# A change to a kernel

A Trainium2 kernel in raw Bass. Each change is traced through the code before it is run; then its result is given, and at the end why.

## The inputs

From the reference program:

~~~python
D_MODEL = 1024
BATCH = 1
SEQ = 256
DEPTH = 2
N_MIXERS = 2
N_HEADS = 16
HEAD_DIM = D_MODEL // N_HEADS
BLOCK_Q = 128
POOL_WINDOWS = (2, 4, 8, 16)
N_POOL_GROUPS = len(POOL_WINDOWS)
POOL_GROUP = D_MODEL // N_POOL_GROUPS
D_FF = 2816
PLE_DIM = 256
EPS = 1e-6
CHUNK = 64
Q_BLOCK = 128
ROPE_THETA = 10000.0
LN_EPS = 1e-5
RMS_EPS = 1e-6
DN_ALPHA = (2 * DEPTH) ** 0.25
DN_BETA = (8 * DEPTH) ** -0.25
N_MLA = (DEPTH + 1) // 2
N_DSA = DEPTH // 2
MLA_HEADS = 8
MLA_NOPE = 128
MLA_ROPE = 64
MLA_V = 128
MLA_Q_RANK = 384
MLA_KV_RANK = 256
MLA_IN = MLA_Q_RANK + MLA_KV_RANK + MLA_ROPE
DSA_HEADS = 8
DSA_HEAD_DIM = D_MODEL // DSA_HEADS
IDX_HEADS = 8
IDX_DIM = 64
DSA_TOPK_MAX = 256
DSA_HD = DSA_HEADS * DSA_HEAD_DIM
DSA_IN = 3 * DSA_HD + IDX_HEADS * IDX_DIM + IDX_DIM + IDX_HEADS
PEER_HEADS = 8
PEER_NKEYS = 128
PEER_EXPERTS = PEER_NKEYS * PEER_NKEYS
PEER_QDIM = 256
PEER_TOPK = 16
PEER_TOK_BLOCK = 128
_drawn_inputs = setup_inputs
def setup_inputs(seed=0):
    out = dict(first_inputs(seed))
    for name, value in second_inputs(seed + 1).items():
        if name != "x":
            out[name + "_2"] = value
    return out
def setup_inputs(seed=0):
    import zlib
    import numpy as np
    out = dict(_drawn_inputs(seed))
    spreads = {}
    factors = {'q_norm': 3.008,
     'k_norm': 3.19,
     'norm_ple': 3.528,
     'mla_q_norm_2': 8.0,
     'mla_kv_norm_2': 8.0}
    for name, (base, spread) in spreads.items():
        noise = np.random.default_rng([zlib.crc32(name.encode()), seed]).standard_normal(out[name].shape)
        drawn = base * np.exp(spread * noise) if base else spread * noise
        out[name] = __import__('jax').numpy.asarray(drawn.astype(out[name].dtype))
    for name, factor in factors.items():
        out[name] = (out[name] * factor).astype(out[name].dtype)
    return out
~~~

## The kernel

This version passes the check below. Parts that the changes do not touch are left out, as marked.

~~~python
import numpy as np
from contextlib import ExitStack, contextmanager
import concourse.bass as bass
from concourse import mybir
F32 = mybir.dt.float32
F32R = mybir.dt.float32r
U32 = mybir.dt.uint32
ALU = mybir.AluOpType
ACT = mybir.ActivationFunctionType
AX_X = mybir.AxisListType.X
P = 128
D = 1024
# ... lines 13 to 25 left out
H2 = 8
IDX = 64
KEEP = min(256, T // 4)
NK = 128
# ... lines 30 to 50 left out
A_POOLC, A_SCALE = 10240, 12288
M_C, M_QR, M_ROT, M_QRT, M_KRD, M_KRT, M_RA, M_RB, M_SM, M_PT, M_ROPE = (
    0, 2048, 3072, 10240, 11264, 11520, 12288, 13312, 16384, 19456, 27136)
S_I, S_IROT, S_IT, S_KID, S_KIT, S_RA, S_RB, S_SM, S_PT, S_QROT, S_KROT, S_IDX, S_ROPE, S_RELU, S_W, S_SEL = (
    12288, 13568, 10240, 11264, 11520, 14592, 16640, 18688, 21760, 24832, 18688, 26880, 27648, 30720,
    31488, 32256)
E_Q, E_SK, E_S = 0, 4096, 28672
X_P0, X_P1, X_CA, X_CB, X_I1, X_I2, X_G = 0, 256, 512, 768, 1024, 1280, 1536
STICK_COLS, ROPE_COLS = PAIR + 2 * P, 768
def unit_plan():
    ffn = 3 * FC
    plan = []
    for i in range(DEPTH):
        plan += [("ffn", ffn)]
        plan += [("qkv", 3 * KD), ("wo", KD)] if i == 0 else [("pool", KD), ("grp", 2)]
        plan += [("ffn", ffn), ("gate", KD), ("ple", 3)]
    plan += [("mla_in", KD), ("mla_qr", 2), ("mla_qn", 3), ("mla_kn", 2), ("mla_v", 2), ("mla_o", KD)]
    plan += [("peer_q", 16), ("down", NK), ("up", NK)]
    plan += [("dsa_in", 4 * KD), ("dsa_o", KD)]
    plan += [("peer_q", 16), ("down", NK), ("up", NK)]
    return plan
SPREAD = 8
PAIRS = 3
POOL_HOT, ACT_HOT = 2, 2
TOPK_STEPS = 14
KEPT_MLA = 3 + 1 + 1
N_UNITS = sum(n for _, n in unit_plan()) + SPLIT
N_UNITS += N_UNITS % RAW
def unit_at(name, n):
    at = 0
    for part, count in unit_plan():
        if part == name:
            if n == 0:
                return at
            n -= 1
        at += count
    raise ValueError(name)
DOWN_1, UP_1 = unit_at("down", 1), unit_at("up", 1)
QUERY_1 = unit_at("peer_q", 1)
FFN_AT = [unit_at("ffn", n) for n in range(2 * DEPTH)]
FFN_HEAD, FFN_TURNS = 4, 3 * (FC - 2)
def source(u):
    for at in FFN_AT:
        if at + FFN_HEAD <= u < at + FFN_HEAD + FFN_TURNS:
            return u - 2 if (u - at - FFN_HEAD) % 3 == 2 else u + 1
    return u
RELAY_IN, RELAY_OUT = 6, 6
A_RELAY_IN, A_RELAY_OUT = 0, 6144
RELAY_PLAN = [2] + [2, 1] * 10 + [0]
PER_FFN = sum(RELAY_PLAN)
ITEMS = TB * H2
PICKS = ITEMS * K16
ROW_RING, DIAG_RING, GROUP = 9, 8, 2
COPIES_MLA, COPIES_UP = 16, 96
FIRST_SLOT, FIRST_PIECES, PAIRED = 1, (4, 3, 2), 35
def topk_plan():
    pieces = [(j, 0) for j in range(9)]
    for n in range(1, ITEMS):
        pieces += [(j, n) for j in range(3)]
        if n > 1:
            pieces += [(7, n - 1), (8, n - 1)]
        pieces += [(j, n) for j in range(3, 7)]
    pieces += [(7, ITEMS - 1), (8, ITEMS - 1)]
    plan = [[] for _ in range(FIRST_SLOT)]
    at = 0
    while at < len(pieces):
        u = len(plan) - FIRST_SLOT
        n = FIRST_PIECES[u] if u < len(FIRST_PIECES) else 2 if at < PAIRED else 1
        plan.append(pieces[at:at + n])
        at += n
    return plan + [[]] * (2 * H2 + NK - len(plan))
TOPK = topk_plan()
BEST_AT = [next(u for u in range(len(TOPK)) if (5, n) in TOPK[u]) for n in range(ITEMS)]
EXP_AT = {BEST_AT[n] + (1 if n else 2): n for n in range(ITEMS)}
SEARCHED = max(u for u in range(len(TOPK)) if TOPK[u])
GAINS_AT, FINISH_AT = SEARCHED + 1, SEARCHED + 5
GATE_RING = 4
SINGLES = 8
GROUPS = [range(p, p + GROUP) for p in range(0, PICKS - SINGLES, GROUP)] + [range(p, p + 1)
                                                                              for p in range(PICKS - SINGLES, PICKS)]
# ... lines 131 to 136 stand in the diff
    def value(self, sem):
        v = self.at.get(sem.name, 0)
        return v if self.i is None else v + self.step.get(sem.name, 0) * self.i
    def after(self, sem, n=1):
        self.at[sem.name] = self.at.get(sem.name, 0) + n
        return self.value(sem)
    skip = after
    @contextmanager
    def loop(self, turns, steps):
        base = dict(self.at)
        self.step = {s.name: n for s, n in steps}
        with self.eng.Fori(0, turns) as i:
            self.i = i
            yield i
        for name in set(self.at) | set(self.step):
            grew = self.at.get(name, 0) - base.get(name, 0)
            assert grew == self.step.get(name, 0), (name, grew, self.step.get(name, 0))
            self.at[name] = base.get(name, 0) + grew * turns
        self.i, self.step = None, {}
def program(nc, stream, x_in_dram, consts, stickc, poolc, scalec, ropec, lnc, subkeys, out):
    with ExitStack() as ctx:
        base = -(-nc.sbuf_base // 32) * 32
        hots_at = base + 4 * ARENA
        raw_at = hots_at + 4 * 2 * KD * T
        arena = ctx.enter_context(nc.sbuf_tensor("arena", [P, ARENA], F32))
        first_hot = ctx.enter_context(nc.sbuf_tensor("first_hot", [P, HOT, 4, NK], F32))
        second_hot = ctx.enter_context(nc.sbuf_tensor("second_hot", [P, HOT, 4, NK], F32))
        raw = ctx.enter_context(nc.sbuf_tensor("raw", [P, RAW, UNIT], F32))
        split_room = ctx.enter_context(nc.sbuf_tensor("split_room", [P, SPLIT, UNIT], F32))
        def in_place(name, shape, offset):
            return nc.alloc_sbuf_tensor_at(name, shape, F32R, offset=offset)
        act_both = in_place("act_both", [P, 2, KD, T], hots_at)
        act_hi, act_lo = act_both[:, 0], act_both[:, 1]
        w_lo = in_place("w_lo", [P, RAW, UNIT], raw_at)
        w_hi = in_place("w_hi", [P, SPLIT, UNIT], raw_at + 4 * RAW * UNIT)
        h_hi = in_place("h_hi", [P, 2, T], base + 4 * (A_FFN + 4 * T))
        h_lo = in_place("h_lo", [P, 2, T], base + 4 * (A_FFN + 6 * T))
        def sb(name, shape, dt=F32):
            return ctx.enter_context(nc.sbuf_tensor(name, shape, dt))
        def sem(name):
            return ctx.enter_context(nc.semaphore(name))
        x = sb("x", [P, TB, D])
        cst = sb("cst", [P, N_CONST])
        zero = sb("zero", [1, P], F32R)
        small = sb("small", [P, 96])
        stats = sb("stats", [P, 48])
        pad = sb("pad", [P, 2048])
        hot = sb("hot", [P, 4, T])
        rank = sb("rank", [P, 112])
        rank_u = sb("rank_u", [P, 80], U32)
        ps = ctx.enter_context(nc.psum_tensor("ps", [P, 8, 512], F32))
        landed = [sem(f"landed{s}") for s in range(RAW)]
        hi_done = sem("hi_done")
        lo_done = sem("lo_done")
        unit_used = sem("unit_used")
        x_in = [sem(f"x_in{b}") for b in range(TB)]
        consts_in, stick_in, pool_in, rope_in, ln_in, subkeys_in = (
            sem(n) for n in ("consts_in", "stick_in", "pool_in", "rope_in", "ln_in", "subkeys_in"))
        first_ln_in = sem("first_ln_in")
        act_step = sem("act_step")
        gate_ready = sem("gate_ready")
        roots_spread = sem("roots_spread")
        roots_kept = sem("roots_kept")
        half_roots = sem("half_roots")
        sigma_ready = sem("sigma_ready")
        dve_step = sem("dve_step")
        x_ready = sem("x_ready")
        stat_ready = sem("stat_ready")
        mean_ready = sem("mean_ready")
        part_done = sem("part_done")
        var_ready = sem("var_ready")
        rstd_ready = sem("rstd_ready")
        scale_ready = sem("scale_ready")
        rows_ready = sem("rows_ready")
        turned = sem("turned")
        turned_hi = sem("turned_hi")
        act_ready = sem("act_ready")
        turned_kept = sem("turned_kept")
        acc_kept = sem("acc_kept")
        low_kept = sem("low_kept")
# ... lines 217 to 241 left out
        work_kept = sem("work_kept")
# ... lines 243 to 332 left out
        def _(sp):
# ... lines 334 to 338 left out
            def feed(first, end):
                turns = (end - first) // RAW
                if turns:
                    with sp.Fori(0, turns) as i:
                        for u in range(first, first + RAW):
                            sp.wait_ge(unit_used, i * RAW + (u - RAW + 1))
                            sp.dma_start(raw[:, u % RAW, :], stream[i * RAW + source(u)]).then_inc(landed[u % RAW], 16)
                for u in range(first + RAW * turns, end):
                    sp.wait_ge(unit_used, u - RAW + 1)
# ... lines 348 to 356 left out
            for u in range(2 * H2):
                if u < RAW:
                    sp.wait_ge(unit_used, QUERY_1 + u - RAW + 1)
                elif u < QUERY_SLOTS:
                    sp.wait_ge(unit_used, QUERY_1)
                else:
                    sp.wait_ge(unit_used, QUERY_1 + u - QUERY_SLOTS + 1)
# ... lines 364 to 498 left out
        def _(act):
            t = Tally(act, {unit_used.name: -SPLIT})
# ... lines 501 to 504 left out
            def split(n=1):
                for _ in range(n):
                    u = units[0]
                    units[0] += 1
                    act.wait_ge(landed[u % RAW], t.after(landed[u % RAW], 16))
                    free = t.after(unit_used)
                    if u >= SPLIT:
                        act.wait_ge(unit_used, free)
                    act.activation(w_hi[:, u % SPLIT, :], raw[:, u % RAW, :], ACT.Copy).then_inc(hi_done, 1)
            def unit_steps(n):
                return [(landed[s], 16 * n // RAW) for s in range(RAW)] + [(unit_used, n)]
# ... lines 516 to 560 left out
            def product_done():
                act.wait_ge(unit_used, t.value(unit_used))
# ... lines 563 to 589 left out
            def ffn():
                def chunk(s, units_after=1, splits=3, spread_roots=False):
                    act.wait_ge(unit_used, t.value(unit_used) + units_after)
# ... lines 593 to 663 left out
            def keep_query(u, used):
                act.wait_ge(unit_used, used + u + 1)
# ... lines 666 to 745 left out
            for i in range(DEPTH):
# ... lines 747 to 762 left out
                                                 accum_out=small[:, 8 + 2 * c + b:9 + 2 * c + b])
                    ins.then_inc(stat_ready, 1)
                    for b in range(3):
                        act.wait_ge(turned, t.after(turned))
                        for k in range(2 * b, min(2 * b + 2, 5)):
                            ins = act.activation(act_hi[:, k, :], ps[:, 4 + b, (k % 2) * T:(k % 2) * T + T],
                                                 ACT.Copy, scale=cst[:, G_MLA + k:G_MLA + k + 1])
                        if b == 2:
                            ins = act.activation(area(M_KRT, T), ps[:, 6, T:2 * T], ACT.Copy)
                        ins.then_inc(turned_hi, 1)
                    split(2)
                    product_done()
                    for b in range(TB):
                        ins = act.activation(tok(M_QR, 512)[:, b, :], ps[:, b, :], ACT.Copy)
                    ins.then_inc(acc_kept, 1)
                    split(3)
                    product_done()
                    for b in range(4):
                        ins = act.activation(area(A_QT + 512 * b, 512), ps[:, 4 + b, :], ACT.Copy)
                    ins.then_inc(acc_kept, 1)
                    split(2)
                    product_done()
                    for b in range(4):
                        ins = act.activation(area(A_KT + 512 * b, 512), ps[:, b, :], ACT.Copy)
                    ins.then_inc(acc_kept, 1)
                    split(2)
                    keep_acc(v_tok, 1)
                    keep_turned(area(M_QRT, 1024), range(2))
                    attention(M_SM, M_PT)
                else:
                    relu = blk(S_RELU, 2, PAIR)
                    def relus(heads):
                        for h in heads:
                            act.wait_ge(i_done, t.after(i_done))
                            if h >= 2:
                                act.wait_ge(relu_used, t.after(relu_used))
                            act.activation(relu[:, h % 2, :], ps[:, 4 + h % 4, 0:PAIR],
                                           ACT.Relu).then_inc(relu_done, 1)
                    split(KD)
                    keep_acc(tok(S_I, 584), 0, 584)
                    split(4)
                    keep_turned(area(S_IT, 1024), range(2))
                    act.wait_ge(turned, t.after(turned))
                    act.activation(area(S_KIT, T), ps[:, 2, 0:T], ACT.Copy).then_inc(turned_kept, 1)
                    split(4)
                    keep_acc(q_tok, 1)
                    split(4)
                    relus(range(4))
                    split(2)
                    relus(range(4, H2))
                    t.skip(relu_used, 2)
                    split(2)
                    keep_acc(k_tok, 0)
                    split(KD)
                    keep_acc(v_tok, 1)
                    keep_turned(area(A_QT, 2048), range(4))
                    keep_turned(area(A_KT, 2048), range(4, 8))
                    attention(S_SM, S_PT)
                if i == 1:
                    split(KD - SPLIT)
                    layer_norm()
                    turned_whole(2 * i)
                    gathered()
                    layer_norm([1])
                    continue
                split(KD - 1)
                layer_norm()
                split()
                turned_ln(2 * i)
                used = t.value(unit_used)
                for u in range(2 * H2):
                    if u == 2:
                        keep_scores(0)
                    keep_query(u, used)
                    split()
                    if u % 2 == 0 and u > 2:
                        keep_scores(u // 2 - 1)
                    if u in EXP_AT:
                        exp_gates(EXP_AT[u], column(EXP_AT[u]))
                keep_scores(H2 - 1)
                for c in range(NK):
                    if c >= NK - ITEMS:
# ... lines 845 to 851 stand in the diff
                        act.dma_start(pad[:, :], lnc[0]).then_inc(first_ln_in, 16)
                    if u in EXP_AT:
                        exp_gates(EXP_AT[u], column(EXP_AT[u]))
                def chunk_high(c):
                    act.wait_ge(weighted, c + 1)
# ... lines 857 to 862 stand in the diff
                split(RING - 1)
                layer_norm()
                split()
        @block.vector
        def _(dve):
            t = Tally(dve)
            units = [0]
            relayed = [0]
            def step(ins):
                ins.then_inc(dve_step, 1)
                dve.wait_ge(dve_step, t.after(dve_step))
            def split(n=1):
                for _ in range(n):
                    u = units[0]
                    units[0] += 1
                    dve.wait_ge(hi_done, t.after(hi_done))
                    dve.tensor_tensor(w_lo[:, u % RAW, :], raw[:, u % RAW, :],
                                      w_hi[:, u % SPLIT, :].bitcast(F32), ALU.subtract).then_inc(lo_done, 1)
            def product_done(pending=0):
                dve.wait_ge(unit_used, t.at[hi_done.name] + pending - SPLIT)
            def inverse_root(b, squares, eps):
                dve.tensor_scalar(small[:, b:b + 1], squares, 1.0 / D, eps, ALU.mult,
                                  ALU.add).then_inc(var_ready, 1)
                dve.wait_ge(rstd_ready, t.after(rstd_ready))
            def turned_low(gain=None, at=4):
                for b in range(4):
                    dve.wait_ge(turned_hi, t.after(turned_hi))
                    if gain is None:
                        ins = dve.tensor_tensor(act_lo[:, 2 * b:2 * b + 2, :].rearrange("p k t -> p (k t)"),
                                                ps[:, at + b, :],
                                                act_hi[:, 2 * b:2 * b + 2, :].rearrange("p k t -> p (k t)").bitcast(F32),
                                                ALU.subtract)
                    else:
                        for k in (2 * b, 2 * b + 1):
                            ins = low_with_gain(k, ps[:, at + b, (k % 2) * T:(k % 2) * T + T], gain)
                    ins.then_inc(act_ready, 1)
            def low_with_gain(k, src, gain):
                return dve.scalar_tensor_tensor(act_lo[:, k, :], src, cst[:, gain + k:gain + k + 1],
                                                act_hi[:, k, :].bitcast(F32), ALU.mult, ALU.subtract)
            def turned_ln():
                for b in range(4):
                    dve.wait_ge(turned_hi, t.after(turned_hi))
                    dve.tensor_tensor(act_lo[:, 2 * b:2 * b + 2, :], xT[:, 2 * b:2 * b + 2, :],
                                      act_hi[:, 2 * b:2 * b + 2, :].bitcast(F32), ALU.subtract).then_inc(act_ready, 1)
            def variance(b):
                dve.wait_ge(stat_ready, t.after(stat_ready, HALVES))
                at = 8 + HALVES * b
                step(dve.tensor_tensor(small[:, at:at + 1], small[:, at:at + 1], small[:, at + 1:at + 2], ALU.add))
                dve.tensor_scalar(small[:, b:b + 1], small[:, at:at + 1], 1.0 / D, EPS, ALU.mult,
                                  ALU.add).then_inc(var_ready, 1)
            def early_norm(g, pending, first=False, at=4):
                if first:
                    dve.wait_ge(consts_in, 16)
                    split()
                turned_low(G_NORM + KD * g, at)
                split()
                for b in range(TB):
                    variance(b)
                split(pending - first - 1)
            def late_norm(g, pending):
                turned_low(G_NORM + KD * g)
                split(pending)
                for b in range(TB):
                    variance(b)
            def part(n, pending):
                if n < PARTS - 1:
                    dve.wait_ge(part_done, t.after(part_done))
                else:
                    product_done(pending)
                return n // HALVES, half(n % HALVES)
            def ffn():
                def relay(n):
                    dve.wait_ge(relay_in[n % RELAY_IN], 16 * (n // RELAY_IN + 1))
                    if n >= RELAY_OUT:
                        dve.wait_ge(relay_out[n % RELAY_OUT], 64 * (n // RELAY_OUT))
                    dve.transpose(area(A_RELAY_OUT + UNIT * (n % RELAY_OUT), UNIT)
                                  .rearrange("p (c k s) -> p c k s", c=4, k=KD),
                                  area(A_RELAY_IN + UNIT * (n % RELAY_IN), UNIT)
                                  .rearrange("p (k c r) -> p c k r", k=KD, c=4)).then_inc(relay_turned, 1)
                def relays(c):
# ... lines 943 to 1098 left out
            def finish_block(b, loaded, value):
                dve.wait_ge(loaded, value)
# ... lines 1101 to 1103 left out
            def finish_x():
                t.after(ln_in, 16)
                for b in range(TB):
                    finish_block(b, ln_in, t.value(ln_in))
# ... lines 1108 to 1143 left out
            for i in range(DEPTH):
# ... lines 1145 to 1354 left out
                def finish_and_merge(n):
                    finish_gates(n)
                    merge(n, 0)
                def merge_rest(n):
                    merge(n, 1)
                chain = [first8, first8_at, second8, second8_at, best8, best16, decode, finish_and_merge, merge_rest]
                def rows_gathered():
                    def weigh(g):
                        dve.wait_ge(gelu_done, g + 1)
                        c = slice(GROUPS[g][0], GROUPS[g][-1] + 1)
                        dve.tensor_tensor(weights[:, c], gelus[:, c], gates[:, c], ALU.mult).then_inc(weight_ready, 1)
                    x_rows = tok(E_XP, D)
                    def gain_and_root(b):
                        dve.wait_ge(mean_ready, t.after(mean_ready))
                        if b == 0:
                            dve.wait_ge(ln_in, t.after(ln_in, 16))
                        step(dve.scalar_tensor_tensor(x_rows[:, b, :], x[:, b, :], small[:, 12 + b:13 + b], ln_g,
                                                      ALU.add, ALU.mult))
                        dve.wait_ge(stat_ready, t.after(stat_ready))
                        dve.tensor_scalar(small[:, b:b + 1], small[:, 4 + b:5 + b], 1.0 / D, LN_EPS, ALU.mult,
                                          ALU.add).then_inc(var_ready, 1)
                    def leave(b):
                        dve.wait_ge(rstd_ready, t.after(rstd_ready))
                        for h in range(HALVES):
                            dve.scalar_tensor_tensor(x[:, b, half(h)], x_rows[:, b, half(h)], small[:, 16 + b:17 + b],
                                                     ln_b[:, half(h)], ALU.mult, ALU.add).then_inc(x_ready, 1)
                    def dot(p, b):
                        dve.wait_ge(row_in[p % ROW_RING], 16 * (p // ROW_RING + 1))
                        dve.scalar_tensor_tensor(
                            row[:, p % ROW_RING, 0:D], row[:, p % ROW_RING, 0:D], 1.0, x_rows[:, b, :], ALU.mult, ALU.mult,
                            accum_out=dots[:, p:p + 1]).then_inc(dot_done, 1)
                    for piece in chain[:7]:
                        piece(0)
                    finish_x()
                    dve.wait_ge(x_ready, PARTS * 4 * DEPTH + TB * 3)
                    for b in range(TB):
                        ins = dve.tensor_copy(x_rows[:, b, :].rearrange("p (a k s) -> p a k s", a=4, k=KD),
                                              x[:, b, :].rearrange("p (k a s) -> p a k s", k=KD, a=4))
                    step(ins)
                    for n in range(ITEMS):
                        for k in range(K16):
                            p = K16 * n + k
                            dot(p, n % 2)
                            if n == ITEMS - 1 and k == 4:
                                dve.wait_ge(up_used, K16 * (ITEMS - 1))
                                for h in range(HALVES):
                                    residual(0, h, half(h))
                                mean(0)
                            if n == ITEMS - 1 and k == 6:
                                gain_and_root(0)
                            if n == ITEMS - 1 and k == 12:
                                leave(0)
                            if k == 0:
                                finish_gates(n)
                            if n == 0 and k < 7:
                                chain[k](1)
                            elif n and k in (0, 2, 4) and n + 1 < ITEMS:
                                chain[4 + k // 2](n + 1)
                            elif k in (8, 10, 12, 14) and n + 2 < ITEMS:
                                chain[k // 2 - 4](n + 2)
                            if p < PICKS - SINGLES:
                                if p % GROUP == GROUP - 1 and p >= GROUP:
                                    weigh(p // GROUP - 1)
                            else:
                                g = PAIRED_GROUPS + p - (PICKS - SINGLES)
                                if g == PAIRED_GROUPS:
                                    weigh(g - 1)
                                weigh(g)
                    dve.wait_ge(part_done, t.after(part_done))
                    residual(1, 0, half(0))
                    dve.wait_ge(up_used, PICKS)
                    residual(1, 1, half(1))
                    mean(1)
                    gain_and_root(1)
                    leave(1)
                if i == 1:
                    rows_gathered()
                    continue
                dve.wait_ge(blanked, NK * NK * T // (P * 4 * T) * 16)
                step(dve.scalar_tensor_tensor(pad[:, X_P1:X_P1 + P], ident, 1.0, iota, ALU.mult, ALU.mult,
# ... lines 1435 to 1441 stand in the diff
                        finish_block(u - FINISH_AT, first_ln_in, 16)
                def weigh_chunk(c):
                    dve.wait_ge(work_kept, c + 1)
                    dve.wait_ge(gates_in[c % GATE_RING], 16 * (c // GATE_RING + 1))
                    dve.tensor_tensor(keep[:, c, :], keep[:, c, :], hot[:, c % GATE_RING, :],
                                      ALU.mult).then_inc(weighted, 1)
                def chunk_low(c):
                    dve.wait_ge(eh_hi, c + 1)
                    dve.tensor_tensor(act_lo[:, c % RING, :], keep[:, c, :], act_hi[:, c % RING, :].bitcast(F32),
                                      ALU.subtract).then_inc(eh_ready, 1)
                weigh_chunk(0)
# ... lines 1453 to 1458 stand in the diff
                    if c + RING + 2 < NK:
                        weigh_chunk(c + RING + 2)
                    chunk_low(c + RING)
                split(RING - 1)
                layer_norm()
        @block.tensor
        def _(pe):
            t = Tally(pe)
            units = [0]
            def unit():
                pe.wait_ge(lo_done, t.after(lo_done))
                units[0] += 1
                return units[0] - 1
            def mm3(dst, lhs, rhs, first, last, **kw):
                pe.matmul(dst, lhs[0], rhs[0], start=first, stop=False, **kw)
                pe.matmul(dst, lhs[0], rhs[1], start=False, stop=False, **kw)
                return pe.matmul(dst, lhs[1], rhs[0], start=False, stop=last, **kw)
            def w(s, lo, n):
                return w_hi[:, s % SPLIT, lo:lo + n], w_lo[:, s % RAW, lo:lo + n]
            def a(k, lo=0, n=T):
                return act_hi[:, k, lo:lo + n], act_lo[:, k, lo:lo + n]
            def rows(set_, n_units, n=D, fresh=True, at=0, then={}, by_part=False, late=()):
                for k in range(n_units):
                    if (fresh and k % 2 == 0) or k in late:
                        pe.wait_ge(act_ready, t.after(act_ready))
                    s = unit()
                    for b in range(TB):
                        lhs = a(at + k, P * b, P)
                        for lo in range(0, n, 512):
                            m = min(512, n - lo)
                            ins = mm3(ps[:, 4 * set_ + 2 * b + lo // 512, 0:m], lhs, w(s, lo, m), k == 0,
                                      k == n_units - 1)
                            if by_part and k == n_units - 1 and (b, lo) != (TB - 1, 512):
                                ins.then_inc(part_done, 1)
                    ins.then_inc(unit_used, 1)
                    if k in then:
                        then[k]()
            def turn(blocks, bank):
                for n, src in enumerate(blocks):
                    for b in range(TB):
                        ins = pe.transpose(ps[:, bank, T * n + P * b:T * n + P * b + P], src[:, b, :], ident)
                ins.then_inc(turned, 1)
            def turn_rows(src, banks):
                for n, bank in enumerate(banks):
                    turn([src[:, :, P * k:P * k + P] for k in (2 * n, 2 * n + 1)], bank)
            def turn_by_halves(src, ready=None, before=0, loaded=None, at=4):
                for b in range(TB):
                    if loaded is not None:
                        pe.wait_ge(loaded[b], 16)
                    for k in range(KD):
                        if ready is not None and k % (KD // HALVES) == 0:
                            pe.wait_ge(ready, before + HALVES * b + k // (KD // HALVES) + 1)
                        ins = pe.transpose(ps[:, at + k // 2, T * (k % 2) + P * b:T * (k % 2) + P * b + P],
                                           src[:, b, P * k:P * k + P], ident)
                        if b == TB - 1 and k % 2:
                            ins.then_inc(turned, 1)
            def norm(src=sq):
                turn_by_halves(src, rows_ready, t.value(rows_ready))
                t.skip(rows_ready, PARTS)
            def late_norm(changes, at=4):
                turn_by_halves(x, x_ready, PARTS * (changes - 1), at=at)
            def open_acc():
                for b in range(4):
                    pe.matmul(ps[:, b, :], zero[0:1, :], zero[0:1, :].unsqueeze(1).broadcast_to([1, 4, P]),
                              start=True, stop=False, skip_group_check=True)
            def ffn():
                def features(bank, fresh=False):
                    s = unit()
                    for k in range(KD):
                        if fresh and k % 2 == 0:
                            pe.wait_ge(act_ready, t.after(act_ready))
                        high, low = w(s, P * k, P)
                        pe.matmul(ps[:, bank, :], high, act_both[:, :, k, :], start=k == 0, stop=k == KD - 1,
                                  skip_group_check=True)
                        ins = pe.matmul(ps[:, bank, T:2 * T], low, act_hi[:, k, :], start=False, stop=k == KD - 1,
                                        skip_group_check=True)
                    return ins
                def gate_up(s, fresh=False):
                    features(4 + 2 * s, fresh).then_inc(unit_used, 1)
                    features(5 + 2 * s).then_inc(unit_used, 1)
                def down(s, last=False):
# ... lines 1540 to 1548 left out
                    ins.then_inc(unit_used, 1)
# ... lines 1550 to 1648 left out
            for i in range(DEPTH):
# ... lines 1650 to 1669 left out
                else:
# ... lines 1671 to 1691 left out
                    ins.then_inc(unit_used, 2)
# ... lines 1693 to 1706 left out
                ins.then_inc(unit_used, 3)
                pe.wait_ge(sigma_ready, t.after(sigma_ready, TB))
            t.skip(x_ready, PARTS * (4 * DEPTH - 1))
            for i in range(DEPTH):
# ... lines 1711 to 1715 left out
                if i == 0:
# ... lines 1717 to 1727 left out
                    ins.then_inc(unit_used, 1)
# ... lines 1729 to 1731 left out
                    ins.then_inc(unit_used, 1)
                    def head_features(first_bank, depth, at):
                        for n in range(H2 * depth):
                            if n % 8 == 0:
                                if n:
                                    ins.then_inc(unit_used, 1)
# ... lines 1738 to 1741 left out
                        ins.then_inc(unit_used, 1)
# ... lines 1743 to 1792 left out
                def expert_features(bank, fresh=False, then={}):
# ... lines 1794 to 1800 left out
                    ins.then_inc(unit_used, 1)
                def whole_features(u):
# ... lines 1803 to 1808 left out
                    ins.then_inc(unit_used, 1)
# ... lines 1810 to 1881 left out
                def expert_down(j, last=False):
# ... lines 1883 to 1890 left out
                    ins.then_inc(unit_used, 1)
# ... lines 1892 to 2027 left out
~~~

## The check

Each version is built for the chip and then run in the instruction-level simulator with its race detector on. The run must end, and the outputs must be finite and agree with the reference within bounds. A version can fail by a data race, a semaphore race, a deadlock, NaN or inf, wrong values, a read of memory that it has not written, or a refusal by the build. The simulator fills memory that was never written with NaN and refuses most reads of bytes that still belong to an earlier tile. The race detector takes semaphore waits and drains, with what follows from them, as order. Queue order serves between TensorE's matmuls and transposes, except in the row-tile case below; on another engine it does not order a compute instruction's write after an earlier compute instruction's read, whatever the distance. It also counts as data races, when nothing orders them, two engines on one PSUM bank and 32-partition quadrant, reads included; two matmuls from different row tiles of one tiling mode into one bank and quadrant; and two Pool instructions in which different Q7 cores both read or both write the same 16 partitions, the cores being counted from each operand's start partition. A wait on an engine's compute instruction covers its earlier compute instructions. Most reads of SBUF or PSUM bytes last written under another tensor's name are refused, padding included.

## Change 1, to the kernel above

~~~diff
--- before.py
+++ after.py
@@ -131,6 +131,7 @@
 PAIRED_GROUPS = (PICKS - SINGLES) // GROUP
 E_INDEX, E_DIAG, E_ROWS, E_XP = 6144, 6400, 7424, 25856
 Q_EARLY = 5
+HELD_SPLITS = 2
 class Tally:
     def __init__(self, eng, start=()):
         self.eng, self.at, self.step, self.i = eng, dict(start), {}, None
@@ -845,7 +846,8 @@
                         act.wait_ge(scores_taken, c - (NK - ITEMS) + 1)
                     act.wait_ge(unit_used, t.value(unit_used) + 1)
                     act.activation(keep[:, c, :], ps[:, 4 + c % 4, 0:T], ACT.Gelu).then_inc(work_kept, 1)
-                    split()
+                    if c < NK - HELD_SPLITS:
+                        split()
                     u = 2 * H2 + c
                     if u == GAINS_AT:
                         act.wait_ge(value_ready, ITEMS)
@@ -857,6 +859,8 @@
                     act.activation(act_hi[:, c % RING, :], keep[:, c, :], ACT.Copy).then_inc(eh_hi, 1)
                 for c in range(RING):
                     chunk_high(c)
+                    if c == 1:
+                        split(HELD_SPLITS)
                 for c in range(NK - RING):
                     split()
                     chunk_high(c + RING)
@@ -1435,7 +1439,8 @@
                                               accum_out=token[:, 0:1]))
                 step(dve.tensor_scalar(token[:, 1:2], token[:, 0:1], float(P), None, ALU.add))
                 for u in range(2 * H2 + NK):
-                    split()
+                    if u < 2 * H2 + NK - HELD_SPLITS:
+                        split()
                     for piece, n in TOPK[u]:
                         chain[piece](n)
                     if u in (FINISH_AT, FINISH_AT + 1):
@@ -1453,6 +1458,8 @@
                 weigh_chunk(1)
                 for c in range(RING):
                     chunk_low(c)
+                    if c == 1:
+                        split(HELD_SPLITS)
                     weigh_chunk(c + 2)
                 for c in range(NK - RING):
                     split()
~~~

### Trace

1. Hunks in order.
- H1: constant `HELD_SPLITS = 2`.
- H2: ScalarE skips `split()` at c = 126, 127 of the gelu loop; touches `landed`, `unit_used`, `hi_done`, `w_hi`, `raw`.
- H3: ScalarE issues `split(2)` after `chunk_high(1)`; touches `weighted`, `eh_hi`.
- H4: VectorE skips `split()` for the last two u (2·H2+NK = 144, so u = 142, 143); touches `hi_done`, `lo_done`, `w_lo`.
- H5: VectorE issues `split(2)` after `chunk_low(1)`; touches `eh_ready`.

2. Counts. Each engine drops two splits and adds two back, provided RING ≥ 2. RING is left out; `weigh_chunk(0)`, `weigh_chunk(1)` and `weigh_chunk(c + 2)` fit a ring of several slots. Unit numbers, `landed` targets and final totals are unchanged. The operands are the same SBUF tensors on the same engines.

3. Lookahead. ScalarE's tally starts `unit_used` at `-SPLIT`. After splitting unit u, `t.value(unit_used)` = u+1−SPLIT, and the split waits for that value. For i = 0: `split(KD - 1)` and `split()` leave the count SPLIT units into the query units, since `used = t.value(unit_used)` with `keep_query` waiting `used + u + 1` means `used` = Q, the first query unit. After 16 more splits the value is Q+16 = D0, the first down unit, with D0+SPLIT units split. In trip c the split is unit D0+SPLIT+c. Let U0 = D0+128. The held units are U0+SPLIT−2 and U0+SPLIT−1.

4. The gelu wait. `act.wait_ge(unit_used, t.value(unit_used) + 1)` reads the tally that `split()` advances through `free = t.after(unit_used)`. Does skipping a split weaken it?
- c = 0: value D0, waits D0+1, unit 0 done.
- c = 64: waits D0+65.
- c = 125: waits D0+126, then splits; value D0+126.
- c = 126: waits D0+127, correct; no split, value stays D0+126.
- c = 127: waits D0+127 again. Before the change this was D0+128.

D0+127 is reached when down unit 126 finishes. The gelu at c = 127 reads `ps[:, 4 + 127 % 4, 0:T]`, bank 7, whose matmuls belong to down unit 127 and are signalled by D0+128.

5. Does the other wait close it? `act.wait_ge(scores_taken, c - (NK - ITEMS) + 1)`: ITEMS = TB·8 = 16, so at c = 127 it waits for 16. Its incrementer is left out. The name and its position before the write of `keep[:, c, :]` suit a guard on the score area being overwritten. The search finishes at SEARCHED: 9 + 15·7 + 14·2 + 2 = 144 pieces; slots 1 to 3 take 9, thirteen paired slots reach 35, 109 singles follow, so the last is u = 125, and `FINISH_AT` = 130. At u = 130 VectorE has waited on `hi_done` only for the split of trip c = 114, which needs `unit_used` ≥ D0+115. No printed line links this semaphore to down unit 127.

6. Earlier ScalarE waits. The last split before trip 127 (c = 125) waits for D0+126. `value_ready` at `GAINS_AT` = 126 (c = 110) and the `exp_gates` waits fall earlier still. None reaches D0+128. So the ScalarE read of bank 7 has no order against TensorE's writes for unit 127. TensorE can start that unit as soon as unit 126 ends, as its split was done SPLIT trips earlier, so the two overlap. The Trainium skill, PSUM page, states that a TensorE write and a ScalarE read on one bank and quadrant collide whatever the columns. The matmul lines of `expert_features(bank, ...)` are left out; the bank and the per-unit increment follow from the passing wait.

7. Deadlock from the move? ScalarE: `chunk_high(0)`, `chunk_high(1)` wait `weighted` ≥ 1, 2. VectorE reaches `weigh_chunk(0)`, `weigh_chunk(1)` after u = 141's split, which needs the `hi_done` of trip c = 125, already issued. `chunk_low(0)`, `chunk_low(1)` need `eh_hi` ≥ 1, 2, given before ScalarE's held splits. Those splits wait `unit_used` ≥ U0−1 and U0, needing down unit 127, which is unit U0−1, split in trip 127−SPLIT, at most 125 when SPLIT ≥ 2. `early_norm` and `split(KD - SPLIT)` leave SPLIT's value unprinted. `chunk_high(2)` needs `weigh_chunk(2)`, issued after `chunk_low(0)`. VectorE's `split(2)` then finds `hi_done` available. No cycle.

8. `act_hi` slots. `chunk_high(0)` now runs with only D0+127 known directly. It waits on `weighted`, which follows `work_kept` c+1 and `gates_in`; neither printed wait covers down unit 127. If the down matmuls read `act_hi` as the transposed activations, the write to slot 0 is a second unordered pair, later than step 6. `chunk_low(0)` writing `act_lo` shares it.

9. Ranking. The gelu at c = 127 lacks order against unit 127's matmuls on every schedule, and the race detector should flag it at that read, before stale values reach `keep[:, 127, :]` or the output. The `act_hi` overwrite comes second. A data race on PSUM bank 7 is expected.

Verdict before the run: it fails with a data race (chance of passing: 4 in 100).

### Result

The version failed with a data race.

~~~text
PsumBankConflict: PSUM bank conflict (core 0): Activation READ(ps) and the earlier PE WRITE(ps) both use PSUM bank 7, partitions 0-31, and nothing orders them: the earlier instruction is PE instruction #8900 and engine Activation is only synchronized with PE instructions through #8894.
Prior Instruction I-19080 :  PE Matmult out=[dt.float32@ps_set+3584:[[4096, 128], [1, 256]]] in=[dt.float32r@act_both_49_set+256:[[4096, 128], [1, 256]], dt.float32r@w_lo_50_set+4224:[[6144, 128], [1, 128]]] start_tensor_calc=False stop_tensor_calc=False tile_size=(128, 128) tile_position=(0, 0) 
Current Instruction I-6076 : ACT Activation wait:S[unit_used]>=496 out=[dt.float32@arena_set+32512:[[32768, 128], [1, 256]]] in=[dt.float32@ps_set+3584:[[4096, 128], [1, 256]], 0, 1, 0] func=ActivationFunctionType.Gelu  update:S[work_kept]++1
~~~

## Trying a fix

Steps 4 to 6 found this fault. The Activation is the gelu at c = 127: its output offset 32512 is 127 · 256, its input offset 3584 is bank 7. Its wait, `unit_used` >= 496, is step 4's stale D0+127, reaching PE only through #8894, not #8900.

~~~diff
--- before.py
+++ after.py
@@ -845,5 +845,5 @@
                     if c >= NK - ITEMS:
                         act.wait_ge(scores_taken, c - (NK - ITEMS) + 1)
-                    act.wait_ge(unit_used, t.value(unit_used) + 1)
+                    act.wait_ge(unit_used, t.value(unit_used) + 1 + max(0, c - (NK - HELD_SPLITS)))
                     act.activation(keep[:, c, :], ps[:, 4 + c % 4, 0:T], ACT.Gelu).then_inc(work_kept, 1)
                     if c < NK - HELD_SPLITS:
~~~

The added term is 0 through c = 126 and 1 at c = 127, so the last gelu waits for 497, after down unit 127. The `act_hi` writes, and through `eh_hi` the `act_lo` writes, follow that wait. Unit 127 was split SPLIT trips earlier, so no cycle arises if SPLIT is at least 2. The held splits keep their targets. The remaining risk lies in left-out lines that leaned on the old split positions. Chance of passing: 91 in 100.

The patched version passed the check.

The run confirms that the higher count in the wait at c = 127 removes the report, and that the moved splits neither deadlock nor bring another race or a wrong value in the simulator; the patched version was not run on a chip. The patch cures the fault. It restores the target the wait had before the change, adds no other order, and keeps the held splits. The printed lines show no second place to mend.

## Why change 1 failed

Two engines may touch one PSUM bank and 32-partition quadrant only one after the other, with order between them such as a semaphore wait. A read of a finished product must be ordered after its last write, here by a wait for a count that includes that write. The rule comes from the message and from the Trainium skill, "PSUM — Partial Sum Buffer". Before the change, `split()` in each trip raised the tally by one, which kept the next gelu's target in step. With the split of c = 126 skipped, the gelu at c = 127 waited again for 496, the count that down unit 126 reaches, while the product in bank 7 is down unit 127's.

A chip could be harmed (not run): for accesses that overlap, that page gives a collision error and wrong reads, and the gelu could take an unfinished sum.

The trace in hindsight. Step 4 decided it, and steps 5 and 6 ruled out another order; with the message's 496, D0 = 369. Step 5 (the incrementer of `scores_taken`), step 6 (`value_ready`, `exp_gates`, `expert_features`), step 8 (`gates_in`) and steps 2 and 7 (RING, SPLIT) rested on left-out lines. The message settles steps 5 and 6: ScalarE is synchronized only through PE #8894, and the writer targets bank 7. It also settles step 8's condition: the matmul reads `act_both` at offset 256, inside `act_hi`. Whether the `act_hi` pair was unordered stays open, since the incrementer of `gates_in` is left out. It was never reported by itself, and the patched wait at c = 127 comes before the `chunk_high` writes and so orders them in either case. The patched version, with the same moved splits, bears out step 7's absence of a cycle in the simulator.

To carry over. When a call that advances a semaphore tally is skipped or moved out of a loop, recompute every wait that reads the tally between the old place of the call and the new one, against the producer's real increment.
